# A change to a kernel

A Trainium2 kernel in raw Bass. Each change is traced through the code before it is run; then its result is given, and at the end why.

## The inputs

From the reference program:

~~~python
D_MODEL = 1024
BATCH = 1
SEQ = 512
DEPTH = 2
DEC_BATCH = 8
DEC_SEQ = 1
PAST_LEN = 1024
PAGE_SIZE = 128
N_MIXERS = 2
N_NSA_LAYERS = (DEPTH + 1) // 2
N_SSM_LAYERS = DEPTH // 2
N_HEADS = 16
HEAD_DIM = 64
N_KV_HEADS = 4
GROUP = N_HEADS // N_KV_HEADS
CMP_BLOCK = 32
CMP_STRIDE = 16
CMP_RATIO = CMP_BLOCK // CMP_STRIDE
SEL_BLOCK = 64
TOP_N = 16
WINDOW = 512
Q_CHUNK = 64
ROPE_THETA = 10000.0
Q_W = N_HEADS * HEAD_DIM
KV_W = N_KV_HEADS * HEAD_DIM
IN_W = Q_W + 6 * KV_W + 3 * N_HEADS
SSM_GROUP = 16
SSM_GROUPS = D_MODEL // SSM_GROUP
SSM_STATE = 64
D_FF = 4 * D_MODEL
EPS = 1e-6
NEG = -1e30
FORCE = 1e9
kernel_name = 'nsa_s5_hybrid_decoder_step'
~~~

The reference program's inputs, by name, type and shape:

~~~text
x_prompt: float32 [1, 512, 1024]
x_sample: float32 [8, 1, 1024]
cache_kv_cmp: float32 [1, 80, 128, 2, 4, 64]
cache_kv_sel: float32 [1, 80, 128, 2, 4, 64]
cache_kv_win: float32 [1, 8, 512, 2, 4, 64]
state_ssm: float32 [1, 8, 2, 64, 64]
page_table: int32 [8, 8]
norm_g: float32 [2, 4, 1024]
mlp_w1: float32 [2, 1024, 4096]
mlp_w2: float32 [2, 4096, 1024]
nsa_w_in: float32 [1, 1024, 2608]
nsa_w_o: float32 [1, 1024, 1024]
nsa_cmp_w1: float32 [1, 2, 2048, 64]
nsa_cmp_w2: float32 [1, 2, 64, 64]
nsa_cmp_pe: float32 [1, 2, 32, 64]
s5_a_re: float32 [1, 64, 64]
s5_a_im: float32 [1, 64, 64]
s5_log_dt: float32 [1, 64]
s5_b_re: float32 [1, 64, 64, 16]
s5_b_im: float32 [1, 64, 64, 16]
s5_c_re: float32 [1, 64, 16, 64]
s5_c_im: float32 [1, 64, 16, 64]
s5_d: float32 [1, 1024]
s5_w_glu: float32 [1, 1024, 1024]
s5_b_glu: float32 [1, 1024]
~~~

## The kernel

This version passes the check below. Parts that the changes do not touch are left out, as marked.

~~~python
from contextlib import ExitStack, contextmanager
import numpy as np
import concourse.bass as bass
from concourse import mybir
F32 = mybir.dt.float32
I32 = mybir.dt.int32
ACT = mybir.ActivationFunctionType
ALU = mybir.AluOpType
AX = mybir.AxisListType
P = 128
D = 1024
SEQ = 512
NB = 8
T = SEQ + NB
HALF = T // 2
KD = D // P
QT = SEQ // P
DFF = 4 * D
KF = DFF // P
NH, HD, NKV, GRP = 16, 64, 4, 4
KVW = NKV * HD
ROW = 2 * KVW
PAST, PAGE = 1024, 128
NPAGE = PAST // PAGE
POOL_PAGES = (5 * NB * NPAGE + 3) // 4
WIN = 512
# ... lines 27 to 30 left out
NCP = NSUBP - 1
# ... lines 32 to 37 left out
G, CH, NS = 64, 16, 64
GP = G // 2
L = 8
NCH = SEQ // L
# ... lines 42 to 61 left out
    seen = np.broadcast_to(cend <= qpos, (P, GRP, QT, NCP))
# ... lines 63 to 79 left out
        self.psum = ctx.enter_context(nc.psum_tensor("psum", [P, 8, 512], F32))
    def buf(self, name, shape, dt=F32, ctx=None):
        return (ctx or self.ctx).enter_context(self.nc.sbuf_tensor(name, shape, dt))
    def sem(self, name):
        self.sems.append(self.nc.alloc_semaphore(name=name))
        return self.sems[-1]
# ... lines 86 to 93 left out
def stage_inputs(c):
    nc, ps = c.nc, c.psum
# ... lines 96 to 99 left out
    with ExitStack() as mine:
# ... lines 101 to 103 left out
        with nc.Block() as block:
# ... lines 105 to 125 left out
            def _(pe):
# ... lines 127 to 144 left out
                nc.tensor.transpose(ps[:, 5, 2 * P:2 * P + 2 * KD], d_rows[:], c.ident[0:2 * KD, 0:2 * KD]).then_inc(turned, 1)
            @block.vector
            def _(dve):
# ... lines 148 to 158 left out
                nc.vector.tensor_copy(c.al[:], ps[:, 5, 0:2 * P].rearrange("p (i x) -> p i x", i=2)[:, :, 0:G + GP]).then_inc(kept, 1)
                nc.vector.tensor_copy(c.cols[:], ps[:, 5, 2 * P:2 * P + 2 * KD]).then_inc(kept, 1)
def rms_parts(c, name, src, sq, rs, src_ready=lambda eng: None):
    nc, ps = c.nc, c.psum
    squared, added, summed, rooted, ready = (c.sem(f"{name}_{x}") for x in ("squared", "added", "summed", "rooted", "ready"))
    rs = rs[:]
    def act_part(act):
        src_ready(act)
        for k in range(KD):
            if k >= 4:
                act.wait_ge(added, k - 3)
            nc.scalar.activation(sq[:, 3 if k == 0 else (k - 1) % 3, :], src[:, k, :], ACT.Square).then_inc(squared, 1)
# ... lines 171 to 173 left out
    def pe_part(pe):
        pe.wait_ge(added, KD - 1)
        for h in range(2):
            mm = nc.tensor.matmul(ps[:, h, 0:HALF], c.ones[:], sq[:, 3, h * HALF:(h + 1) * HALF], start=True, stop=True)
        mm.then_inc(summed, 1)
    def dve_part(dve):
        src_ready(dve)
        for k in range(1, KD):
            dve.wait_ge(squared, k + 1)
            if k >= 2:
                dve.wait_ge(added, k - 1)
            nc.vector.tensor_add(sq[:, 3, :], sq[:, 3, :], sq[:, (k - 1) % 3, :]).then_inc(added, 1)
        dve.wait_ge(summed, 1)
        dve.wait_ge(rooted, 2)
        nc.vector.reciprocal(rs, rs).then_inc(ready, 1)
        dve.wait_ge(ready, 1)
    return act_part, pe_part, dve_part
def norm_parts(c, name, src, dst, layer, which, sq, rs):
    nc = c.nc
    act_part, pe_part, rms_dve = rms_parts(c, name, src, sq, rs)
    done = c.sem(f"{name}_done")
    def dve_part(dve):
        rms_dve(dve)
        for k in range(KD):
            col = (layer * 4 + which) * KD + k
            nc.vector.scalar_tensor_tensor(dst[:, k, :], src[:, k, :], c.g_cols[:, col:col + 1], rs[:],
                                           ALU.mult, ALU.mult).then_inc(done, 1)
    return act_part, pe_part, dve_part, done
# ... lines 202 to 216 stand in the diff
CK = 8
NG = 512
class Linear:
# ... lines 220 to 235 left out
    def evacuated(self, eng):
        for sem in self.last:
            eng.wait_ge(sem, 4 + 8 * self.groups // len(self.last))
    def run(self, x, evac, before=None, after=None, then=None, side=None):
        c, nc, ps = self.c, self.c.nc, self.c.psum
        name, kt, nchunk, per, filled, freed = self.name, self.kt, self.nchunk, self.per, self.filled, self.freed
        w, body = c.w, per * nchunk
        with ExitStack() as mine:
            act_evac, dve_evac, self.last = evac(c, name, filled, freed, per, self.groups // per, mine)
            with nc.Block() as block:
                @block.sync
                def _(sp):
                    for j in range(self.ahead, self.loads):
                        if j >= 2:
                            self.wait_read(sp, j - 2)
                        self.load(sp, j)
                    if then is not None:
                        for j in range(2):
                            self.wait_read(sp, self.loads - 2 + j)
                            then.load(sp, j)
                        then.ahead = 2
                @block.tensor
                def _(pe):
                    if before is not None:
                        before[1](pe)
                    pe.sem_inc(freed[0], 4)
                    pe.sem_inc(freed[1], 4)
                    with pe.Fori(0, self.groups // per) as it:
                        for j in range(body):
                            s, chunk = j % 2, j % nchunk
                            pe.wait_ge(self.landed[s], it * (16 * body // 2) + 16 * (j // 2 + 1))
                            for k in range(CK):
# ... lines 268 to 270 left out
                                for m in range(NG // P):
                                    for h in range(2):
                                        bank = m * 2 + h
# ... lines 274 to 285 left out
                def _(act):
                    if before is not None:
                        before[0](act)
                    if side is not None:
                        side[0](act)
                    act_evac(act)
                    if after is not None:
                        after[0](act)
                @block.vector
                def _(dve):
                    if before is not None:
                        before[2](dve)
                    if side is not None:
                        side[1](dve)
                    dve_evac(dve)
                    if after is not None:
                        after[2](dve)
                if after is not None:
                    @block.gpsimd
                    def _(pool):
                        if side is not None:
                            side[2](pool)
                        after[3](pool)
def evac_copy(dst):
    def make(c, name, filled, freed, per, iters, mine):
        nc, ps = c.nc, c.psum
# ... lines 312 to 322 left out
        nc, ps = c.nc, c.psum
        squared = c.sem(f"{name}_squared")
        tmp = c.buf(f"{name}_relu", [P, 4, HALF], ctx=mine)
# ... lines 326 to 342 left out
    nc, ps = c.nc, c.psum
# ... lines 344 to 348 left out
            def _(pe):
                for i in range(2 * (QT + 1)):
                    t, kk = i // 2, i % 2
                    n = rows_of(t)
                    if i >= 4:
                        pe.wait_ge(kept, i - 3)
                    for k in range(4):
                        mm = nc.tensor.transpose(ps[0:n, i % 4, k * P:(k + 1) * P],
                                                 c.hT[:, kk * 4 + k, t * P:t * P + n], c.ident[:])
                    mm.then_inc(turned, 1)
            @block.vector
            def _(dve):
                for i in range(2 * (QT + 1)):
                    t, kk = i // 2, i % 2
                    n = rows_of(t)
                    dve.wait_ge(turned, i + 1)
                    nc.vector.tensor_copy(yr[0:n, t, kk * 512:kk * 512 + 512], ps[0:n, i % 4, :]).then_inc(kept, 1)
            @block.sync
            def _(sp):
                for t in range(QT + 1):
                    sp.wait_ge(kept, 2 * t + 2)
                    dst = c.dram["y_prompt"][0, t * P:(t + 1) * P, :] if t < QT else c.dram["y_sample"][:, 0, :]
                    sp.dma_start(dst, yr[0:rows_of(t), t, :]).then_inc(out, 16)
                sp.wait_ge(out, 16 * (QT + 1))
# ... lines 373 to 378 left out
        lin.run(x, evac, after=residual_parts(c, f"mix_out{layer}", y, layer, 1, sq, rs, lin.evacuated), then=up)
# ... lines 380 to 384 left out
        up.run(c.xT, evac_sq_relu(hid), before=norm_parts(c, f"mlp_in{layer}", c.hT, c.xT, layer, 2, sq, rs), then=down)
# ... lines 386 to 388 left out
def stage_project(c, norm):
    nc, ps = c.nc, c.psum
# ... lines 391 to 396 left out
    t1_sem, link, gated, written = c.sem("proj_t1"), c.sem("proj_link"), c.sem("proj_gate_exp"), c.sem("proj_written")
    with ExitStack() as mine:
        w = c.buf("proj_w", [P, 2, KD, NG], ctx=mine)
        wg = c.buf("proj_gate_w", [P, KD, 3 * NH], ctx=mine)
        tmp = c.buf("proj_tmp", [P, T], ctx=mine)
# ... lines 402 to 405 left out
        with nc.Block() as block:
# ... lines 407 to 505 left out
            def _(dve):
# ... lines 507 to 525 left out
                for b in range(3):
                    for t in range(QT + 1):
                        n = rows_of(t)
                        dve.wait_ge(freed, nq + b * (QT + 1) + t + 1)
                        if b == 0:
                            dve.sem_inc(roped, 1)
# ... lines 532 to 554 left out
    c.cmp_w_ready, c.cmp_landed = c.sem("cmp_w_ready"), [c.sem(f"cmp_landed{s}") for s in range(RQ)]
# ... lines 556 to 564 left out
def compress_first_loads(c, sp):
    for kv in range(2):
        w = c.dram["nsa_cmp_w1"][0, kv].rearrange("(r t d) e -> r d t e", r=2, d=HD)
        for r in range(2):
            for copy in range(2):
                sp.dma_start(c.cmp_w1[copy * HD:(copy + 1) * HD, kv, :, r], w[r]).then_inc(c.cmp_w_ready, 16)
        for d in range(2):
            sp.dma_start(c.cmp_w2[:, kv, d], c.dram["nsa_cmp_w2"][0, kv]).then_inc(c.cmp_w_ready, 16)
# ... lines 573 to 575 left out
def stage_compress(c):
    nc, ps = c.nc, c.psum
    units, quads = NB // 2 + 1, 4
    steps = 2 * units
    w_ready, landed, pe_turned = c.cmp_w_ready, c.cmp_landed, c.sem("cmp_pe_turned")
    raw, w1, w2, pe_rows = c.cmp_raw, c.cmp_w1, c.cmp_w2, c.cmp_pe_rows
    turned, kept, summed = c.sem("cmp_turned"), [c.sem("cmp_kept_dve"), c.sem("cmp_kept_act")], c.sem("cmp_summed")
    quad_read = c.sem("cmp_quad_read")
# ... lines 584 to 589 stand in the diff
        bias = c.buf("cmp_bias", [P, 2], ctx=mine)
        tmp = c.buf("cmp_tmp", [HD, 2, 512], ctx=mine)
        gel = c.buf("cmp_gelu", [HD, 2, 512], ctx=mine)
# ... lines 593 to 595 left out
        first = [min(n for n, x in enumerate(turns) if x[0] == i) for i in range(steps)] + [len(turns)]
        def wait_kept(eng, n):
            for e in range(2):
                if (n + 1 - e) // 2 > 0:
                    eng.wait_ge(kept[e], (n + 1 - e) // 2)
        def empty(eng, copy, n):
            i, q, hp = turns[n]
            if n == first[i] + n % 2 and i >= 2:
                eng.wait_ge(summed, i - 1)
            eng.wait_ge(turned, n + 1)
            w = 4 * PAGE // STRIDE
# ... lines 607 to 612 stand in the diff
                    if g >= RQ:
                        sp.wait_ge(quad_read, g - RQ + 1)
# ... lines 615 to 620 stand in the diff
                for kv in range(2):
                    for a in range(2 * STRIDE):
                        mm = nc.tensor.matmul(ps[0:HD, 7, 64 + kv:65 + kv], w1[0:HD, kv, a % STRIDE, a // STRIDE, :],
                                              pe_cols[:, kv * 2 * STRIDE + a:kv * 2 * STRIDE + a + 1],
                                              start=(a == 0), stop=(a == 2 * STRIDE - 1))
                    mm.then_inc(bias_done, 1)
                def tail(i):
                    kv = i % 2
# ... lines 629 to 644 left out
                def turn(n):
                    i, q, hp = turns[n]
                    u, kv = divmod(i, 2)
# ... lines 648 to 653 left out
                    for j in range(4):
                        src = quad_slot(c, g)[:, j, cols] if u < units - 1 else c.kv[:, j, 0, cols]
                        mm = nc.tensor.transpose(ps[:, n % 3, j * P:(j + 1) * P], src, c.ident[:])
                    mm.then_inc(turned, 1)
                    if u < units - 1 and kv == 1 and hp == 1:
                        pe.wait_ge(turned, n + 1)
                        pe.sem_inc(quad_read, 1)
# ... lines 661 to 672 left out
                for i in range(steps + 1):
                    done = 0
                    here = range(first[i], first[i + 1]) if i < steps else range(0)
                    for k, n in enumerate(here):
                        turn(n)
                        if i >= 1:
# ... lines 679 to 681 left out
                            done = upto
# ... lines 683 to 689 left out
            def _(act):
                def finish(i):
                    kv = i % 2
# ... lines 693 to 700 left out
                    for z in range(2):
                        bank = ps[HD:P, 3 + i % 2 * 2 + z, 0:2 * nb * per].rearrange("p (a b n) -> p a b n", a=2, b=nb)
# ... lines 703 to 708 left out
                    nc.scalar.activation(gel[:, i % 2, 0:cols], tmp[:, i % 2, 0:cols], ACT.Gelu_apprx_tanh).then_inc(gelued, 1)
                for i in range(steps):
                    for n in range(first[i], first[i + 1]):
                        if n % 2 == 1:
                            empty(act, nc.scalar.copy, n)
                    if i >= 1:
                        finish(i - 1)
# ... lines 716 to 721 stand in the diff
                nc.vector.tensor_copy(bias[HD:P, :], ps[0:HD, 7, 64:66]).then_inc(bias_kept, 1)
                def copy_out(i):
                    u, kv = divmod(i, 2)
                    nq, nb, per, nk = shape_of(i)
                    dve.wait_ge(out_filled, i + 1)
                    bank = ps[:, 7, :]
                    if kv == 0:
                        v = bank[:, 0:NKV * nb * nk].rearrange("p (h b n) -> p h b n", h=NKV, b=nb)
# ... lines 730 to 737 left out
                    elif u == units - 1:
                        nc.vector.tensor_copy(c.vcp[0:nk, :], bank[0:nk, 0:KVW]).then_inc(out_kept, 1)
                    else:
                        nc.vector.tensor_copy(c.vcs[0:nk, 2 * u:2 * u + 2, :],
                                              bank[0:nk, :].rearrange("p (b x) -> p b x", b=2)).then_inc(out_kept, 1)
                def add(i):
# ... lines 744 to 746 left out
                    for z in range(2):
                        bank = ps[0:HD, 3 + i % 2 * 2 + z, 0:2 * nb * per].rearrange("p (a b n) -> p a b n", a=2, b=nb)
# ... lines 749 to 762 left out
def stage_prompt_attention(c):
    nc, ps = c.nc, c.psum
    turned, kept = c.sem("att_k_turned"), c.sem("att_k_kept")
    with ExitStack() as mine:
        kT = c.buf("att_kT", [P, 2, NKV, SEQ], ctx=mine)
        pcT = c.buf("att_pcT", [NCP, NH, SEQ], ctx=mine)
        with nc.Block() as block:
            @block.tensor
            def _(pe):
                for n in range(4):
                    kind, a = divmod(n, 2)
                    for t in range(QT):
                        mm = nc.tensor.transpose(ps[:, n, t * P:(t + 1) * P], c.kv[:, t, 1 + kind, a * P:(a + 1) * P], c.ident[:])
                    mm.then_inc(turned, 1)
            @block.vector
            def _(dve):
                for n in range(4):
                    kind, a = divmod(n, 2)
                    dve.wait_ge(turned, n + 1)
                    for to in range(2):
                        nc.vector.tensor_copy(kT[to * HD:(to + 1) * HD, kind, 2 * a, :], ps[0:HD, n, :]).then_inc(kept, 1)
            @block.scalar
            def _(act):
                for n in range(4):
                    kind, a = divmod(n, 2)
                    act.wait_ge(kept, 2 * (n + 1))
                    for to in range(2):
                        nc.scalar.copy(kT[to * HD:(to + 1) * HD, kind, 2 * a + 1, :], ps[HD:P, n, :])
        scored, masked, least_d, subbed, exped, scaled = (c.sem(f"attc_{x}") for x in ("scored", "masked", "least", "sub", "exp", "scaled"))
# ... lines 792 to 797 left out
            def wide(x):
                return x.unsqueeze(2).to_broadcast([P, GRP * QT, NCP])
# ... lines 800 to 859 left out
                def _(act):
                    n = 0
                    for h in range(NKV + 1):
                        if h < NKV:
                            act.wait_ge(subbed, h + 1)
                            s = sc[:, h % 2].rearrange("p g t k -> p (g t k)")
                            nc.scalar.activation(s, s, ACT.Exp, scale=-1.0).then_inc(exped, 1)
                        if h >= 1:
                            for g in range(GRP):
                                act.wait_ge(turned_p, n + 1)
                                nc.scalar.copy(pcT[:, n, :], ps[0:NCP, 4 + n % 3, :]).then_inc(kept_p, 1)
                                n += 1
        scored, lowered, exped, recip, scaled, turned_u, kept_u, unit_mul = (
            c.sem(f"att_{x}") for x in ("scored", "lowered", "exped", "recip", "scaled", "turned", "kept", "read"))
# ... lines 874 to 876 left out
        with ExitStack() as here:
# ... lines 878 to 883 left out
            with nc.Block() as block:
                @block.tensor
                def _(pe):
# ... lines 887 to 901 left out
                    def values(n):
                        head, kind, i = unit(n)
                        hp, par = head // 2, head % 2
# ... lines 905 to 924 left out
                def _(dve):
                    for n in range(NU + 1):
                        if n < NU:
                            head, kind, i = unit(n)
# ... lines 929 to 934 left out
                        if n >= 1:
                            m = n - 1
                            head, kind, i = unit(m)
# ... lines 938 to 942 left out
                            nc.vector.tensor_scalar(pr[:, m % 4, 0:w], pr[:, m % 4, 0:w], tot[:, m % 4:m % 4 + 1], gate,
                                                    ALU.mult, ALU.mult).then_inc(scaled, 1)
                @block.scalar
                def _(act):
                    def keep(n):
                        head, kind, i = unit(n)
# ... lines 949 to 954 left out
                    def keep_o(hp):
                        act.wait_ge(o_filled, 4 * (hp + 1))
                        nc.scalar.copy(c.oT[:, hp, 0:SEQ], ps[:, 6 + hp % 2, :]).then_inc(o_kept, 1)
                    for n in range(NU + LAG + 3):
                        if n < NU:
                            head, kind, i = unit(n)
# ... lines 961 to 965 left out
                            keep(n - LAG)
                        if n >= LAG_PV and (n - LAG_PV) % (4 * QT) == 4 * QT - 1:
                            keep_o((n - LAG_PV) // (4 * QT))
# ... lines 969 to 1007 stand in the diff
    win = c.dram["cache_kv_win"][0].rearrange("b (c t) s h d -> b t c (s h d)", t=P)
    win_out = c.dram["kv_win_sample"][0].rearrange("b t s h d -> b t (s h d)")
# ... lines 1010 to 1013 left out
    link, exped, a_ready = c.sem("sa_link"), c.sem("sa_exp"), c.sem("sa_exp_ready")
    imp_in, imp_out, p_turn, p_kept, o_done, o_kept, o_rows = (
        c.sem(f"sa_{x}") for x in ("imp_in", "imp_out", "p_turned", "p_kept", "o_done", "o_kept", "o_rows"))
    with ExitStack() as mine:
        raw = c.buf("sa_raw", [P, RS, NC_S, KVW], ctx=mine)
        def wait_landed(eng, n):
            eng.wait_ge(landed[n % RS], 16 * (NPAGE + 1) * (n // RS + 1))
# ... lines 1021 to 1033 left out
        with nc.Block() as block:
            @block.sync
            def _(sp):
                for n in range(2 * NB):
                    kv, b = divmod(n, NB)
# ... lines 1039 to 1053 left out
            def _(pool):
                for n in range(2 * NB):
                    kv, b = divmod(n, NB)
                    s, cols = n % RS, slice(kv * KVW, (kv + 1) * KVW)
                    wait_landed(pool, n)
                    pool.dma_start(win_out[b, 0:P - 1, cols], raw[1:P, s, NKC, :]).then_inc(written[s], 16)
                    pool.dma_start(win_out[b, P - 1:WIN - 1, cols].rearrange("(c t) x -> t c x", t=P),
                                   raw[:, s, NKC + 1:, :]).then_inc(written[s], 16)
                for s in range(RS):
                    pool.wait_ge(written[s], 32 * len(range(s, 2 * NB, RS)))
# ... lines 1064 to 1154 left out
            def _(dve):
# ... lines 1156 to 1193 left out
                nc.vector.tensor_scalar(s_cmp[:], s_cmp[:], c.gates_s[:, 0:1], None, ALU.mult).then_inc(a_ready, 1)
# ... lines 1195 to 1213 left out
                for kv2 in range(2):
                    for par in range(2):
                        for a in range(2):
                            for bg in range(2):
                                src = ps[kv2 * HD:(kv2 + 1) * HD, 3, (bg * 2 + a) * P:(bg * 2 + a + 1) * P]\
                                    .rearrange("p (q a v j r) -> p a v r j q", a=4, v=2, j=2, r=2)
                                nc.vector.tensor_copy(c.oT[par * HD:(par + 1) * HD, a * 4 + kv2 * 2:a * 4 + kv2 * 2 + 2, SEQ + bg * 4:SEQ + bg * 4 + 4],
                                                      src[:, a, kv2, par]).then_inc(o_kept, 1)
def stage_nsa(c):
    with ExitStack() as outer:
# ... lines 1224 to 1227 left out
        c.kv = c.buf("kv", [P, QT + 1, 3, ROW], ctx=outer)
        c.gates = c.buf("gates", [P, QT + 1, 3 * NH], ctx=outer)
        c.gates_s = c.buf("gates_s", [P, 3], ctx=outer)
        c.qz = c.buf("qz", [P, 2, 2, NB, P], ctx=outer)
        c.knT = c.buf("knT", [P, 2, 2, NB], ctx=outer)
        c.oT = c.xT
        with ExitStack() as queries:
            c.qT = c.buf("qT", [P, KD, T], ctx=queries)
            c.qrT = c.buf("qrT", [P, KD, T], ctx=queries)
# ... lines 1237 to 1243 stand in the diff
        stage_sample_attention(c)
MAGIC = 1.5 * 2.0 ** 23
# ... lines 1246 to 1251 stand in the diff
    out = []
    for _ in range(parts - 1):
        m, e = np.frexp(x)
# ... lines 1255 to 1258 left out
class Chain:
    def __init__(self, c, eng, name):
        self.eng, self.sem, self.n = eng, c.sem(name), 0
    def __call__(self, ins):
        self.n += 1
        ins.then_inc(self.sem, 1)
        self.eng.wait_ge(self.sem, self.n)
def complex_axpy(eng, link, out, x, table, t, u):
    n, w = x.shape[2], x.shape[3]
    def wide(i):
        return table[:, i].unsqueeze(2).to_broadcast([P, n, w])
    link(eng.tensor_mul(t, x, table[:, 0].unsqueeze(1).unsqueeze(3).to_broadcast([P, 2, n, w])))
    link(eng.tensor_mul(u[:, 0], x[:, 1], wide(2)))
    link(eng.tensor_mul(u[:, 1], x[:, 0], wide(1)))
    link(eng.tensor_add(t, t, u))
# ... lines 1274 to 1281 stand in the diff
    c.pw = flat[:, 0:n_pw].rearrange("p (i e x) -> p i e x", i=2, e=L + 1)
    c.bbx = flat[:, n_pw:n_pw + n_bbx].rearrange("p (g x) -> p g x", g=G)
    c.bby = flat[:, n_pw + n_bbx:n_pw + n_bbx + G * CH].rearrange("p (g x) -> p g x", g=G)
    c.a1p = c.buf("a1p", [P, 3, GP], ctx=keep)
    c.a8p = c.buf("a8p", [P, 3, SUP, GP], ctx=keep)
    def parts(mine):
        def buf(name, shape, dt=F32):
            return c.buf("sd_" + name, shape, dt, ctx=mine)
        s1, s2, s3, s4 = (buf(f"s{i}", [P, A_COLS]) for i in range(4))
# ... lines 1291 to 1296 stand in the diff
        def act_part(act):
            log_dt = dram["s5_log_dt"]
            act.dma_start(dt[:, 0:G], log_dt.to_broadcast([P, G])).then_inc(dt_loaded, 16)
            for i, name in enumerate(("s5_b_re", "s5_b_im")):
# ... lines 1301 to 1304 left out
            for w in range(2):
                half = slice(w * NS, (w + 1) * NS)
                nc.scalar.activation(dt[half, G:], dt[half, 0:G].rearrange("p (q w) -> p w q", w=2)[:, w], ACT.Exp).then_inc(act_sem, 1)
            act.wait_ge(act_sem, 2)
            nc.scalar.activation(dt[:, 0:G], dt[:, 0:G], ACT.Exp).then_inc(act_sem, 1)
# ... lines 1310 to 1313 left out
        def dve_part(dve):
# ... lines 1315 to 1319 left out
            for shift, out in ((0.0, s2), (0.25, s3)):
# ... lines 1321 to 1323 left out
                src = z[:, 1]
                for part in split(TWO_PI, 3):
                    link(ve.scalar_tensor_tensor(out[:], s1[:], -part, src, ALU.mult, ALU.add))
                    src = out[:]
# ... lines 1328 to 1333 left out
            src = z[:, 0]
            for part in split(float(np.log(2.0)), 3):
                link(ve.scalar_tensor_tensor(s4[:], s1[:], -part, src, ALU.mult, ALU.add))
                src = s4[:]
# ... lines 1338 to 1377 left out
            dve.sem_inc(pw_ready, 1)
        def pool_part(pool):
# ... lines 1380 to 1390 left out
            link(ve.tensor_sub(c.bby, c.bby, tmp_p[:]))
            pair = slice(G, A_COLS)
            link(ve.tensor_copy(c.a1p[:, 0:2], pw[:, :, 1, pair]))
            link(ve.tensor_copy(c.a8p[:, 0:2, 0], pw[:, :, L, pair]))
            for j in range(1, SUP):
# ... lines 1396 to 1398 left out
                link(ve.tensor_sub(out[:, 0], q1[:], q2[:]))
                link(ve.tensor_mul(q1[:], x[:, 0], y[:, 1]))
                link(ve.tensor_mul(q2[:], x[:, 1], y[:, 0]))
# ... lines 1402 to 1407 stand in the diff
    nc, ps = c.nc, c.psum
    dram = c.dram
# ... lines 1410 to 1427 stand in the diff
        with nc.Block() as block:
            @block.sync
            def _(sp):
                for i, name in enumerate(("s5_c_re", "s5_c_im")):
# ... lines 1432 to 1437 stand in the diff
                sp.wait_ge(k_written, 64)
# ... lines 1439 to 1494 stand in the diff
                    mm = nc.tensor.matmul(ps[32 * q:32 * q + 32, j // 4, j % 4 * P:(j % 4 + 1) * P], bbx[:, g],
                                          c.mx[:, g, 0:L].rearrange("p e c -> p (e c)"), start=True, stop=True)
                    if g % 16 == 15:
                        mm.then_inc(k_done, 1)
            @block.vector
            def _(dve):
                link = Chain(c, dve, "st_link")
                ve = nc.vector
                norm[2](dve)
# ... lines 1504 to 1527 stand in the diff
                        ins = ve.tensor_copy(kz[32 * q:32 * q + CH, 4 * j:4 * j + 4, (L - 1) * CH:],
                                             ps[32 * q:32 * q + CH, j, :].rearrange("p (g x) -> p g x", g=4))
                    ins.then_inc(k_kept, 1)
def stage_ssm(c):
    nc, ps = c.nc, c.psum
    dram = c.dram
    sent, back = [c.sem(f"ss_u_sent{e}") for e in range(L)], c.sem("ss_u_back")
    cleared, laid = c.sem("ss_cleared"), c.sem("ss_laid")
# ... lines 1536 to 1538 left out
    with ExitStack() as mine:
        def buf(name, shape, ctx=mine):
            return c.buf("ss_" + name, shape, ctx=ctx)
# ... lines 1542 to 1544 left out
        with ExitStack() as here:
            xc = buf("xc", [P, L, KD, COLS], here)
            srow = buf("state_rows", [GP, 2 * NB, P], here)
            with nc.Block() as block:
                @block.vector
                def _(dve):
                    nc.vector.memset(xc[:, :, :, NCH:], 0.0).then_inc(cleared, 1)
                    dve.wait_ge(cleared, 1)
# ... lines 1553 to 1559 left out
                    for k in range(KD):
                        for par in range(2):
                            dve.wait_ge(xd, k + 1)
                            src = ps[0:NS, k % 3 * 2:k % 3 * 2 + 2, 0:4 * COLS].rearrange("p b (q w x) -> p b q w x", q=2, w=2)
# ... lines 1564 to 1567 left out
                def _(act):
                    for k in range(KD):
                        for par in range(2):
                            act.wait_ge(xk, k + 1)
                            src = ps[NS:P, k % 3 * 2:k % 3 * 2 + 2, 0:4 * COLS].rearrange("p b (q w x) -> p b q w x", q=2, w=2)
                            for b in range(2):
                                ins = nc.scalar.copy(x[par * NS:(par + 1) * NS, 1, k * 4 + b * 2:k * 4 + b * 2 + 2, :], src[:, b, :, par, :])
                        ins.then_inc(cleared, 1)
                @block.sync
                def _(sp):
                    sp.dma_start(srow[:], dram["state_ssm"][0].rearrange("b i (q w) n -> q (b i) (w n)", w=2)).then_inc(s_in, 16)
                    for e in range(L):
                        sp.wait_ge(laid, e + 1)
                        sp.dma_start(c.scratch_u[:, e], xc[:, e].rearrange("p k x -> p (k x)")).then_inc(sent[e], 16)
                    for e in range(L):
                        sp.wait_ge(sent[e], 16)
                        sp.dma_start(ut[e * CH:(e + 1) * CH].rearrange("p (g k) x -> p g (k x)", k=KD),
                                     c.scratch_u.rearrange("(g c) e x -> e c g x", c=CH)[e]).then_inc(back, 16)
                @block.tensor
                def _(pe):
                    pe.wait_ge(s_in, 16)
                    for i in range(2 * NB):
                        mm = nc.tensor.transpose(ps[:, 7, i * GP:(i + 1) * GP], srow[:, i, :], c.ident[0:GP, 0:GP])
                    mm.then_inc(s_turned, 1)
                    pe.wait_ge(back, 16 * L)
                    for k in range(KD):
                        if k >= 3:
                            pe.wait_ge(cleared, 1 + k - 2)
                        for g in range(8):
                            mm = nc.tensor.matmul(ps[:, k % 3 * 2 + g // 4, g % 4 * COLS:(g % 4 + 1) * COLS],
                                                  c.wb[:, k * 8 + g, :], ut[:, g * KD + k, :], start=True, stop=True)
                        mm.then_inc(xd, 1)
# ... lines 1600 to 1615 left out
                def _(dve):
                    carry(dve, nc.vector, Chain(c, dve, "ss_link"), 0, DVE_PAIRS)
                @block.gpsimd
                def _(pool):
                    carry(pool, nc.gpsimd, Chain(c, pool, "ss_pool_link"), DVE_PAIRS, GP)
                @block.sync
                def _(sp):
                    for e in range(L):
                        sp.dma_start(c.wb[e * CH:(e + 1) * CH], c.scratch_k[:, :, e * CH:e * CH + P].rearrange("g c x -> c g x")).then_inc(t_in, 16)
        hx_done, y_done, y_kept, y_sent = c.sem("ss_hx_done"), c.sem("ss_y_done"), c.sem("ss_y_kept"), c.sem("ss_y_sent")
        y_back, skipped, st_done = [c.sem(f"ss_y_back{i}") for i in range(2)], c.sem("ss_skipped"), c.sem("ss_st_done")
        st_kept, st_out, zeroed, hi_done = c.sem("ss_st_kept"), c.sem("ss_st_out"), c.sem("ss_zeroed"), c.sem("ss_hx_im_done")
# ... lines 1628 to 1680 left out
                def _(act):
                    for k in range(KD):
                        if k >= 4:
                            act.wait_ge(y_sent, 16 * L * (k // 2 - 1))
                        for h in range(2):
                            act.wait_ge(y_done, 2 * k + h + 1)
                            nc.scalar.copy(yt[:, k // 2 % 2, h * 4:h * 4 + 4, k % 2, :],
                                           ps[:, k % 2 * 2 + h, 0:4 * HCOLS].rearrange("p (g x) -> p g x", g=4)).then_inc(y_kept, 1)
# ... lines 1689 to 1716 left out
    done = c.sem("gelu_done")
    with nc.Block() as block:
        @block.scalar
        def _(act):
            for k in range(KD):
                nc.scalar.activation(dst[:, k, :], src[:, k, :], ACT.Gelu_apprx_tanh).then_inc(done, 1)
def evac_glu(dst, y, bias):
    def make(c, name, filled, freed, per, iters, mine):
        nc, ps = c.nc, c.psum
        gated = c.sem(f"{name}_gated")
        tmp = c.buf(f"{name}_sig", [P, 4, HALF], ctx=mine)
# ... lines 1728 to 1750 left out
        c.wb = c.buf("wb", [P, G, P], ctx=tables)
        c.mx = c.buf("mx", [P, G, L + 1, CH], ctx=tables)
# ... lines 1753 to 1758 left out
        c.ident = c.buf("ident", [P, P])
# ... lines 1760 to 1771 left out
        c.hT = c.buf("hT", [P, KD, T])
# ... lines 1773 to 1806 left out
def kernel(**inputs):
# ... lines 1808 to 1811 left out
    for name, value in [*inputs.items(), *constants().items()]:
        a = np.ascontiguousarray(value)
        arrays[f"in_{name}"] = a
        dram[name] = nc.dram_tensor(f"in_{name}", a.shape, mybir.dt.from_np(a.dtype), kind="ExternalInput").ap()
    for name, shape in OUTPUTS:
        dram[name] = nc.dram_tensor(f"out_{name}", shape, F32, kind="ExternalOutput").ap()
# ... lines 1818 to 1820 left out
~~~

## The check

Each version is built for the chip and then run in the instruction-level simulator with its race detector on. The run must end, and the outputs must be finite and agree with the reference within bounds. A version can fail by a data race, a semaphore race, a deadlock, NaN or inf, wrong values, a read of memory that it has not written, or a refusal by the build. The simulator fills memory that was never written with NaN and refuses most reads of bytes that still belong to an earlier tile. The race detector takes semaphore waits and drains, with what follows from them, as order. Queue order serves between TensorE's matmuls and transposes, except in the row-tile case below; on another engine it does not order a compute instruction's write after an earlier compute instruction's read, whatever the distance. It also counts as data races, when nothing orders them, two engines on one PSUM bank and 32-partition quadrant, reads included; two matmuls from different row tiles of one tiling mode into one bank and quadrant; and two Pool instructions in which different Q7 cores both read or both write the same 16 partitions, the cores being counted from each operand's start partition. A wait on an engine's compute instruction covers its earlier compute instructions. Most reads of SBUF or PSUM bytes last written under another tensor's name are refused, padding included.

## Change 1, to the kernel above

~~~diff
--- before.py
+++ after.py
@@ -202,15 +202,20 @@
 def residual_parts(c, name, y, layer, which, sq, rs, src_ready):
     nc = c.nc
     act_part, pe_part, rms_dve = rms_parts(c, name, y, sq, rs, src_ready)
-    scaled, done = c.sem(f"{name}_scaled"), c.sem(f"{name}_done")
+    scaled, done, done_dve = c.sem(f"{name}_scaled"), c.sem(f"{name}_done_pool"), c.sem(f"{name}_done_dve")
     def dve_part(dve):
         rms_dve(dve)
         for k in range(KD):
             col = (layer * 4 + which) * KD + k
             nc.vector.scalar_tensor_tensor(y[:, k, :], y[:, k, :], c.g_cols[:, col:col + 1], rs[:],
                                            ALU.mult, ALU.mult).then_inc(scaled, 1)
+            if k % 2 == 1 and k > 1:
+                dve.wait_ge(scaled, k)
+                nc.vector.tensor_add(c.hT[:, k - 1, :], c.hT[:, k - 1, :], y[:, k - 1, :]).then_inc(done_dve, 1)
+        dve.wait_ge(scaled, KD)
+        nc.vector.tensor_add(c.hT[:, KD - 1, :], c.hT[:, KD - 1, :], y[:, KD - 1, :]).then_inc(done_dve, 1)
     def pool_part(pool):
-        for k in range(KD):
+        for k in (0, 1, 3, 5):
             pool.wait_ge(scaled, k + 1)
             nc.gpsimd.tensor_add(c.hT[:, k, :], c.hT[:, k, :], y[:, k, :]).then_inc(done, 1)
     return act_part, pe_part, dve_part, pool_part
@@ -584,6 +589,7 @@
     shifted, added, gelued = c.sem("cmp_shifted"), c.sem("cmp_added"), c.sem("cmp_gelued")
     out_filled, out_kept, bias_done, pe_kept = (c.sem(f"cmp_{x}") for x in ("out_filled", "out_kept", "bias_done", "pe_kept"))
     bias_kept = c.sem("cmp_bias_kept")
+    queries_pool, new_keys_pe, new_keys_dve = sample_query_parts(c)
     with ExitStack() as mine:
         xt = c.buf("cmp_xt", [P, 2, STRIDE, 2 * P], ctx=mine)
         pe_cols = c.kcp[0:HD].rearrange("p h n -> p (h n)")[:, 0:4 * STRIDE]
@@ -607,6 +613,9 @@
             at = hp * shape_of(i)[0] * w + q * w
             copy(xt[:, i % 2, :, at:at + w], ps[:, n % 3, :].rearrange("p (x t) -> p t x", t=STRIDE)).then_inc(kept[n % 2], 1)
         with nc.Block() as block:
+            @block.gpsimd
+            def _(pool):
+                queries_pool(pool)
             @block.sync
             def _(sp):
                 for g in range(2, NB * NPAGE // 4):
@@ -615,6 +624,7 @@
                     load_quad(c, sp, g)
             @block.tensor
             def _(pe):
+                new_keys_pe(pe)
                 pe.wait_ge(w_ready, 16 * 13)
                 nc.tensor.transpose(ps[0:HD, 7, 0:4 * STRIDE], pe_rows[:], c.ident[0:4 * STRIDE, 0:4 * STRIDE]).then_inc(pe_turned, 1)
                 pe.wait_ge(pe_kept, 1)
@@ -716,6 +726,7 @@
                 finish(steps - 1)
             @block.vector
             def _(dve):
+                new_keys_dve(dve)
                 dve.wait_ge(pe_turned, 1)
                 nc.vector.tensor_copy(pe_cols, ps[0:HD, 7, 0:4 * STRIDE]).then_inc(pe_kept, 1)
                 dve.wait_ge(bias_done, 2)
@@ -969,39 +980,36 @@
 NKC = PAST // P
 NWC = WIN // P
 NC_S = NKC + NWC
-def stage_sample_queries(c):
+def sample_query_parts(c):
     nc, ps = c.nc, c.psum
     cleared, put, gates_out, k_turned = c.sem("sq_cleared"), c.sem("sq_put"), c.sem("sq_gates"), c.sem("sq_k_turned")
     k_kept = c.sem("sq_k_kept")
-    with nc.Block() as block:
-        @block.vector
-        def _(dve):
-            nc.vector.memset(c.qz[:], 0.0).then_inc(cleared, 1)
-            dve.wait_ge(cleared, 1)
-            for which, src in enumerate((c.qT, c.qrT)):
-                flat = c.qz[:, which].rearrange("p a b x -> p a (b x)")
-                for t in range(KD):
-                    a, kv2 = t // 4, t // 2 % 2
-                    for par in range(2):
-                        h = 2 * t + par
-                        base = flat[kv2 * HD:(kv2 + 1) * HD, a, :]
-                        dst = bass.AP(base.tensor, base.offset + h, [list(base.ap[0]), [P + NH, NB]])
-                        nc.vector.tensor_copy(dst, src[par * HD:(par + 1) * HD, t, SEQ:T]).then_inc(put, 1)
-            dve.wait_ge(k_turned, 1)
-            nc.vector.tensor_copy(c.knT[:], ps[:, 0, 0:4 * NB].rearrange("p (w a b) -> p w a b", w=2, a=2)).then_inc(k_kept, 1)
-        @block.tensor
-        def _(pe):
-            for which in range(2):
-                for a in range(2):
-                    mm = nc.tensor.transpose(ps[:, 0, (which * 2 + a) * NB:(which * 2 + a + 1) * NB],
-                                             c.kv[0:NB, QT, 1 + which, a * P:(a + 1) * P], c.ident[0:NB, 0:NB])
-            mm.then_inc(k_turned, 1)
-        @block.sync
-        def _(sp):
-            for b in range(NB):
-                sp.dma_start(c.gates_s[b * NH:(b + 1) * NH, :],
-                             c.gates[b:b + 1, QT, :].rearrange("o (h w) -> o h w", w=3)).then_inc(gates_out, 16)
-            sp.wait_ge(gates_out, 16 * NB)
+    def pool_part(pool):
+        for b in range(NB):
+            pool.dma_start(c.gates_s[b * NH:(b + 1) * NH, :],
+                           c.gates[b:b + 1, QT, :].rearrange("o (h w) -> o h w", w=3)).then_inc(gates_out, 16)
+        nc.gpsimd.memset(c.qz[:], 0.0).then_inc(cleared, 1)
+        pool.wait_ge(cleared, 1)
+        for which, src in enumerate((c.qT, c.qrT)):
+            flat = c.qz[:, which].rearrange("p a b x -> p a (b x)")
+            for t in range(KD):
+                a, kv2 = t // 4, t // 2 % 2
+                for par in range(2):
+                    h = 2 * t + par
+                    base = flat[kv2 * HD:(kv2 + 1) * HD, a, :]
+                    dst = bass.AP(base.tensor, base.offset + h, [list(base.ap[0]), [P + NH, NB]])
+                    nc.gpsimd.tensor_copy(dst, src[par * HD:(par + 1) * HD, t, SEQ:T]).then_inc(put, 1)
+        pool.wait_ge(gates_out, 16 * NB)
+    def pe_part(pe):
+        for which in range(2):
+            for a in range(2):
+                mm = nc.tensor.transpose(ps[:, 7, 128 + (which * 2 + a) * NB:128 + (which * 2 + a + 1) * NB],
+                                         c.kv[0:NB, QT, 1 + which, a * P:(a + 1) * P], c.ident[0:NB, 0:NB])
+        mm.then_inc(k_turned, 1)
+    def dve_part(dve):
+        dve.wait_ge(k_turned, 1)
+        nc.vector.tensor_copy(c.knT[:], ps[:, 7, 128:128 + 4 * NB].rearrange("p (w a b) -> p w a b", w=2, a=2)).then_inc(k_kept, 1)
+    return pool_part, pe_part, dve_part
 def stage_sample_attention(c):
     nc, ps = c.nc, c.psum
     sel_pages = c.dram["cache_kv_sel"][0].rearrange("g t s h d -> g t (s h d)")
@@ -1237,7 +1245,6 @@
             compress_ctx = queries.enter_context(ExitStack())
             compress_buffers(c, compress_ctx)
             stage_project(c, norm_parts(c, "nsa_in", c.hT, c.xT, 0, 0, c.qrT[:, 0:4], c.qrT[:, 4]))
-            stage_sample_queries(c)
             stage_compress(c)
             compress_ctx.close()
             stage_prompt_attention(c)
@@ -1246,6 +1253,8 @@
 TWO_PI = 2.0 * np.pi
 COLS = NCH + 2 * NB
 HCOLS = NCH + NB
+DVE_GROUPS = 42
+C_BANKS = (2, 3, 4, 7)
 DVE_PAIRS = 21
 A_COLS = G + GP
 def split(x, parts):
@@ -1274,8 +1283,10 @@
     link(eng.tensor_add(out, out, t))
 def ssm_side(c, keep):
     nc, dram = c.nc, c.dram
+    c.scratch_v = nc.dram_tensor("scratch_v", (P, KD, 8 * P), F32, kind="Internal").ap()
     dt_loaded, b_loaded, act_sem, cos_sem = c.sem("sd_dt_loaded"), c.sem("sd_b_loaded"), c.sem("sd_act"), c.sem("sd_cos")
     trig, pw_ready = c.sem("sd_trig"), c.sem("sd_powers_ready")
+    v_out = [c.sem(f"sd_v_out{i}") for i in range(2)]
     c.ut = c.buf("ut", [P, G, COLS], ctx=keep)
     flat = c.ut[:].rearrange("p g x -> p (g x)")
     n_pw, n_bbx = 2 * (L + 1) * A_COLS, G * 2 * CH
@@ -1291,6 +1302,7 @@
         ki, z, dt, f = buf("ki", [P, A_COLS], I32), buf("z", [P, 2, A_COLS]), buf("dt", [P, A_COLS]), buf("f", [P, 2, G])
         bx, by, tmp_p = buf("bx", [P, G, CH]), buf("by", [P, G, CH]), buf("tmp", [P, G, CH])
         q1, q2 = buf("q1", [P, GP]), buf("q2", [P, GP])
+        v = buf("v", [P, 2, 8, L, CH])
         pw, al = c.pw, c.al
         def wide(x, n=G):
             return x.unsqueeze(2).to_broadcast([P, n, CH])
@@ -1402,6 +1414,18 @@
                 link(ve.tensor_add(out[:, 1], q1[:], q2[:]))
             link(ve.tensor_scalar(c.a1p[:, 2], c.a1p[:, 1], -1.0, None, ALU.mult))
             link(ve.tensor_scalar(c.a8p[:, 2], c.a8p[:, 1], -1.0, None, ALU.mult))
+            for k in range(KD):
+                gs, slot = slice(k * 8, k * 8 + 8), v[:, k % 2]
+                if k >= 2:
+                    pool.wait_ge(v_out[k % 2], 16 * (k // 2))
+                link(ve.tensor_copy(slot[:, :, 0, :], c.bbx[:, gs, 0:CH]))
+                for e in range(1, L):
+                    link(ve.tensor_mul(slot[:, :, e, :], c.bbx[:, gs, 0:CH], wide(pw[:, 0, e, gs], 8)))
+                    link(ve.tensor_mul(tmp_p[:, 0:8], c.bby[:, gs], wide(pw[:, 1, e, gs], 8)))
+                    link(ve.tensor_add(slot[:, :, e, :], slot[:, :, e, :], tmp_p[:, 0:8]))
+                pool.dma_start(c.scratch_v[:, k], slot.rearrange("p g e c -> p (g e c)")).then_inc(v_out[k % 2], 16)
+            for i in range(2):
+                pool.wait_ge(v_out[i], 16 * KD // 2)
         return act_part, dve_part, pool_part
     return parts
 def stage_ssm_tables(c, norm):
@@ -1410,18 +1434,15 @@
     loaded, c_turned, c_kept = c.sem("st_loaded"), c.sem("st_c_turned"), c.sem("st_c_kept")
     v_kept = c.sem("st_v_kept")
     m_ready, k_done, k_kept, k_written = c.sem("st_m_ready"), c.sem("st_k_done"), c.sem("st_k_kept"), c.sem("st_k_written")
-    b_ready = c.sem("st_b_ready")
-    v_ready, v_turned = [c.sem("st_v_ready_pool"), c.sem("st_v_ready_dve")], [c.sem("st_v_turned_pool"), c.sem("st_v_turned_dve")]
-    v_order = [(0, 0), (1, 0), (2, 0), (3, 0), (5, 1), (4, 0), (6, 1), (7, 1)]
+    v_in, v_turned, zeroed = [c.sem(f"st_v_in{k}") for k in range(KD)], c.sem("st_v_turned"), c.sem("st_zeroed")
     with ExitStack() as mine:
         def buf(name, shape):
             return c.buf("st_" + name, shape, ctx=mine)
         crow = buf("c_rows", [P, KD, 2, 2, NS])
         cx, cy = buf("cx", [P, G, CH]), buf("cy", [P, G, CH])
-        bbx, bby, pw = c.bbx, c.bby, c.pw
+        bbx, pw = c.bbx, c.pw
         tmp = buf("tmp", [P, G, CH])
         kz = buf("kz", [P, G // 4, (2 * L - 1) * CH])
-        v = buf("v", [P, 2, 8, L, CH])
         tmp_p = c.y[:, 5:7].rearrange("p k t -> p (k t)")[:, 0:G * CH].rearrange("p (g c) -> p g c", c=CH)
         def wide(x, n=G):
             return x.unsqueeze(2).to_broadcast([P, n, CH])
@@ -1432,6 +1453,8 @@
                     cc = dram[name][0].rearrange("(k g) c n -> (g c) k n", k=KD)
                     sp.dma_start(crow[:, :, 0, i], cc).then_inc(loaded, 16)
                     sp.dma_start(crow[:, :, 1, 1 - i], cc).then_inc(loaded, 16)
+                for k in range(KD):
+                    sp.dma_start(c.wb[:, k * 8:(k + 1) * 8].rearrange("p g x -> p (g x)"), c.scratch_v[:, k]).then_inc(v_in[k], 16)
                 sp.wait_ge(k_kept, 4)
                 for q in range(4):
                     sp.dma_start(c.scratch_k.rearrange("(j q) c x -> q c j x", q=4)[q], kz[32 * q:32 * q + CH]).then_inc(k_written, 16)
@@ -1439,56 +1462,43 @@
             @block.scalar
             def _(act):
                 norm[0](act)
-                seen = [0, 0]
-                for k, who in v_order:
-                    for h in range(2):
-                        seen[who] += 1
-                        act.wait_ge(v_turned[who], seen[who])
-                        nc.scalar.copy(c.wb[:, k * 8 + h * 4:k * 8 + h * 4 + 4, :],
-                                       ps[:, 5 + h, :].rearrange("p (g x) -> p g x", g=4)).then_inc(v_kept, 1)
-            def make_v(eng, ve, link, k, who, done, t):
-                gs = slice(k * 8, k * 8 + 8)
-                if done >= 1:
-                    eng.wait_ge(v_turned[who], 2 * done)
-                link(ve.tensor_copy(v[:, who, :, 0, :], bbx[:, gs, 0:CH]))
-                for e in range(1, L):
-                    link(ve.tensor_mul(v[:, who, :, e, :], bbx[:, gs, 0:CH], wide(pw[:, 0, e, gs], 8)))
-                    link(ve.tensor_mul(t[:, 0:8], bby[:, gs], wide(pw[:, 1, e, gs], 8)))
-                    link(ve.tensor_add(v[:, who, :, e, :], v[:, who, :, e, :], t[:, 0:8]))
-                eng.sem_inc(v_ready[who], 1)
+                for n in range(2 * KD):
+                    act.wait_ge(v_turned, n + 1)
+                    nc.scalar.copy(c.wb[:, n * 4:n * 4 + 4, :], ps[:, 5 + n % 2, :].rearrange("p (g x) -> p g x", g=4)).then_inc(v_kept, 1)
+            def make_m(ve, link, g0, g1, t):
+                gs, n = slice(g0, g1), g1 - g0
+                link(ve.tensor_copy(c.mx[:, gs, 0, :], cx[:, gs]))
+                for e in range(1, L + 1):
+                    link(ve.tensor_mul(c.mx[:, gs, e, :], cx[:, gs], wide(pw[:, 0, e, gs], n)))
+                    link(ve.tensor_mul(t[:, gs], cy[:, gs], wide(pw[:, 1, e, gs], n)))
+                    link(ve.tensor_add(c.mx[:, gs, e, :], c.mx[:, gs, e, :], t[:, gs]))
             @block.gpsimd
             def _(pool):
                 link = Chain(c, pool, "st_pool_link")
-                ve = nc.gpsimd
-                link(ve.memset(kz[:], 0.0))
-                pool.sem_inc(b_ready, 1)
-                done = 0
-                for k, who in v_order:
-                    if who == 0:
-                        make_v(pool, ve, link, k, who, done, tmp_p)
-                        done += 1
+                nc.gpsimd.memset(kz[:], 0.0).then_inc(zeroed, 1)
+                pool.wait_ge(norm[3], KD)
+                pool.wait_ge(c_kept, 4)
+                make_m(nc.gpsimd, link, DVE_GROUPS, G, tmp_p)
+                pool.sem_inc(m_ready, 1)
             @block.tensor
             def _(pe):
-                norm[1](pe)
-                pe.wait_ge(norm[3], KD)
                 pe.wait_ge(loaded, 16 * 4)
                 for w in range(2):
                     for k in range(KD):
-                        mm = nc.tensor.transpose(ps[:, 1 + w * 2 + k // 4, k % 4 * P:(k % 4 + 1) * P],
+                        mm = nc.tensor.transpose(ps[:, C_BANKS[w * 2 + k // 4], k % 4 * P:(k % 4 + 1) * P],
                                                  crow[:, k, w].rearrange("p i n -> p (i n)"), c.ident[:])
                     mm.then_inc(c_turned, 1)
-                seen = [0, 0]
-                for n, (k, who) in enumerate(v_order):
-                    seen[who] += 1
-                    pe.wait_ge(v_ready[who], seen[who])
-                    for g in range(8):
-                        if g % 4 == 0 and n >= 1:
-                            pe.wait_ge(v_kept, 2 * n + g // 4 - 1)
-                        mm = nc.tensor.transpose(ps[:, 5 + g // 4, g % 4 * P:(g % 4 + 1) * P],
-                                                 v[:, who, g].rearrange("p e c -> p (e c)"), c.ident[:])
-                        if g % 4 == 3:
-                            mm.then_inc(v_turned[who], 1)
-                pe.wait_ge(m_ready, 1)
+                norm[1](pe)
+                for n in range(2 * KD):
+                    if n % 2 == 0:
+                        pe.wait_ge(v_in[n // 2], 16)
+                    if n >= 2:
+                        pe.wait_ge(v_kept, n - 1)
+                    for j in range(4):
+                        mm = nc.tensor.transpose(ps[:, 5 + n % 2, j * P:(j + 1) * P], c.wb[:, n * 4 + j, :], c.ident[:])
+                    mm.then_inc(v_turned, 1)
+                pe.wait_ge(norm[3], KD)
+                pe.wait_ge(m_ready, 2)
                 pe.wait_ge(c_kept, 4)
                 for g in range(G):
                     q, j = g % 4, g // 4
@@ -1504,24 +1514,15 @@
                 for w in range(2):
                     dve.wait_ge(c_turned, w + 1)
                     for h in range(2):
-                        dst, bank = (cx, cy)[w][:, h * 32:(h + 1) * 32], ps[:, 1 + w * 2 + h, :].rearrange("p (g c) -> p g c", c=CH)
+                        dst, bank = (cx, cy)[w][:, h * 32:(h + 1) * 32], ps[:, C_BANKS[w * 2 + h], :].rearrange("p (g c) -> p g c", c=CH)
                         if w == 0:
                             ve.tensor_scalar(dst, bank, c.sign[:, 0:1], None, ALU.mult).then_inc(c_kept, 1)
                         else:
                             ve.tensor_scalar(dst, bank, -1.0, None, ALU.mult).then_inc(c_kept, 1)
                 dve.wait_ge(c_kept, 4)
-                link(ve.tensor_copy(c.mx[:, :, 0, :], cx[:]))
-                for e in range(1, L + 1):
-                    link(ve.tensor_mul(c.mx[:, :, e, :], cx[:], wide(pw[:, 0, e, 0:G])))
-                    link(ve.tensor_mul(tmp[:], cy[:], wide(pw[:, 1, e, 0:G])))
-                    link(ve.tensor_add(c.mx[:, :, e, :], c.mx[:, :, e, :], tmp[:]))
+                make_m(ve, link, 0, DVE_GROUPS, tmp)
                 dve.sem_inc(m_ready, 1)
-                dve.wait_ge(b_ready, 1)
-                done = 0
-                for k, who in v_order:
-                    if who == 1:
-                        make_v(dve, ve, link, k, who, done, tmp)
-                        done += 1
+                dve.wait_ge(zeroed, 1)
                 for j in range(4):
                     dve.wait_ge(k_done, j + 1)
                     for q in range(4):
~~~

### Trace

1. The hunks, in order.
- `residual_parts`: `c.hT` adds for k = 2, 4, 6, 7 move to VectorE (`done_dve`); Pool keeps 0, 1, 3, 5.
- `stage_compress`: calls `sample_query_parts`; adds a Pool block, `new_keys_pe` and `new_keys_dve` at the heads of the PE and DVE streams.
- `sample_query_parts`: `c.qz` memset and copies move from VectorE to Pool; `gates_s` DMAs move to Pool; key transposes go to bank 7, columns 128 to 159.
- `stage_nsa`: the block `stage_sample_queries` is removed.
- Constants `DVE_GROUPS = 42`, `C_BANKS = (2, 3, 4, 7)`.
- `ssm_side`: DRAM `scratch_v`, `v_out[0..1]`, buffer `sd_v` [P, 2, 8, 8, 16], built on Pool and stored.
- `stage_ssm_tables`: `st_v` removed; `c.wb` loaded from `scratch_v` (`v_in[k]`) and transposed through banks 5, 6; `make_m` split between DVE and Pool; `norm[1](pe)` moved; `zeroed`, `m_ready` now 2.

2. Residual adds. At k = 3 `dve.wait_ge(scaled, 3)` covers the write of `y[:, 2]` before the add reads it; k = 5 adds slice 4 after `scaled` 5, k = 7 adds slice 6 after 7, and the tail adds slice 7 after `wait_ge(scaled, KD)` = 8. Is a slice missed or doubled? DVE has {2, 4, 6, 7}, Pool has {0, 1, 3, 5} with waits 1, 2, 4, 6: eight slices, once each, on disjoint bytes.

3. Bank 7 in `stage_compress`. PE issues four transposes into columns 128:136, 136:144, 144:152, 152:160 on all 128 partitions; the last increments `k_turned`. DVE runs `dve.wait_ge(k_turned, 1)`, then reads `ps[:, 7, 128:160]` and increments `k_kept`. PE goes on to `pe.wait_ge(w_ready, 16 * 13)`, a DMA semaphore, and then writes `ps[0:HD, 7, 0:4 * STRIDE]`, quadrants 0 and 1 of bank 7. Does anything order that write with the DVE read? The hunk prints every PE line between `new_keys_pe(pe)` and the transpose: only the `w_ready` wait, whose increments come from `compress_first_loads` and do not follow from `k_kept`. The DVE read is not after the transpose either, since its wait on `pe_turned` comes after the copy. The next PE wait, `pe_kept`, comes too late. The Trainium skill, "PSUM — Partial Sum Buffer", states that a TensorE write and a VectorE read on one bank and quadrant collide even at disjoint columns. The removed block ended before `stage_compress` began and used bank 0, so this pair is new: an unordered PSUM bank conflict.

4. Pool copies into `c.qz`. `pool.wait_ge(cleared, 1)` orders them after the memset. The destination starts at partition `kv2 * HD`, the source at `par * HD`. For which = 0: t = 0, par = 0 writes from 0 and reads from 0; t = 0, par = 1 writes from 0 and reads from 64; t = 2 (kv2 = 1) writes from 64 and reads from 0. Counting cores from each operand's start, partitions 0:64 are always cores 0 to 3 and partitions 64:128 are always met from start 64, among the copies. Do different cores meet on the same 16 partitions? The memset starts at 0, so core 4 writes partitions 64:80, against core 0 in the t = 2 copy, but the `cleared` wait separates those. Among the copies each half is always addressed from the same start, so the core numbering agrees and the copies do not conflict with each other. Columns: h + 144·b, last 15 + 144·7 = 1023, inside the 1024 of `(b x)`. Whether the build accepts a Pool copy with unequal start partitions the Trainium skill does not say; that stays open. The `gates_s` DMAs end at `wait_ge(gates_out, 128)`.

5. `sd_v` on Pool. Slot k % 2; k = 2 waits `v_out[0]` 16, k = 7 waits `v_out[1]` 48, which is stores 1, 3, 5. The final waits are `16 * KD // 2` = 64, four stores each. One store per semaphore is in flight. Each op passes `link`, so `dma_start` follows the last add's completion. `sd_v` takes 2·8·8·16·4 = 8192 bytes per partition; the total of the enclosing stage cannot be formed from the printed lines. The operands `c.bbx`, `c.bby` and `pw` start at partition 0, as does `slot`.

6. `c.wb` in place. Load k fills groups 8k to 8k+7; PE at n = 2k waits `v_in[k]` 16 and reads groups 4n to 4n+3. ACT overwrites those groups after `v_turned` n + 1, so the write follows the PE read. PE at n = 2 waits `v_kept` 1 before reusing bank 5; n = 15 waits 14, the copy of n = 13 from bank 6. `scratch_v` was complete at the final `v_out` waits of the earlier block.

7. C banks. `w * 2 + k // 4` gives banks 2, 3, 4, 7; the norm uses 0, 1 and the V turns 5, 6, so the early transposes touch no norm bank. DVE reads them after `c_turned` w + 1. The w = 0 reads of banks 2, 3 and the PE writes to 4, 7 are on different banks. The K matmuls write banks `j // 4` = 0 to 3 after `norm[3]` 8 and `c_kept` 4, which cover the earlier readers. Is there a cycle? DVE's norm needs `summed`, which PE gives after transposes that need only `loaded`; ACT finishes `norm[0]` before the V copies. No wait points back.

8. `make_m`. DVE writes groups 0:42 with `tmp`, Pool 42:64 with `tmp_p`, after `c_kept` 4. `tmp_p` is a view of `c.y[:, 5:7]` (1040 floats, 1024 used); Pool first waits `norm[3]` 8. The arguments of that norm are left out. `m_ready` gets one `sem_inc` from each engine after its last `link` wait, and PE waits for 2, the full count. `kz` copies follow `zeroed` 1.

9. Weighing. Steps 2 and 5 to 8 close on quoted waits. Two build risks are possible only: the Pool copies with unequal starts, and the 8 KiB of `sd_v`. The conflict of step 3 rests on printed lines and holds on every schedule, since no wait links the `c.knT` copy with the `pe_rows` transpose. It is met at the start of `stage_compress`, before the SSM stages. The forecast is a data race on PSUM bank 7.

Verdict before the run: it fails with a data race (chance of passing: 4 in 100).

### Result

The version failed with a data race.

~~~text
PsumBankConflict: PSUM bank conflict (core 0): DVE READ(psum) and the earlier PE WRITE(psum) both use PSUM bank 7, partitions 0-31, and nothing orders them: the earlier instruction is PE instruction #357 and engine DVE is only synchronized with PE instructions through #356.
Prior Instruction I-1998 :  PE Matmult wait:S[cmp_w_ready]>=208 out=[dt.float32@psum_set+3584:[[4096, 64], [1, 64]]] in=[dt.float32@ident_set:[[128, 64], [1, 64]], dt.float32@cmp_pe_rows_set:[[64, 64], [1, 64]]] start_tensor_calc=True stop_tensor_calc=True is_transpose=True tile_size=(64, 64) tile_position=(0, 0)  update:S[cmp_pe_turned]++1
Current Instruction I-3095 : DVE TensorCopy wait:S[sq_k_turned]>=1 out=[dt.float32@knT_set:[[32, 128], [1, 32]]] in=[dt.float32@psum_set+3712:[[4096, 128], [1, 32]]]  update:S[sq_k_kept]++1
~~~

## Trying a fix

Step 3 found this: the DVE read is the `c.knT` copy (`sq_k_turned`), and PE #357 is the `pe_rows` transpose (`cmp_pe_turned`), on bank 7, partitions 0-31. PE must wait for `k_kept` before leaving `pe_part`, which guards every later bank 7 write.

~~~diff
--- before.py
+++ after.py
@@ -1007,4 +1007,5 @@
                                          c.kv[0:NB, QT, 1 + which, a * P:(a + 1) * P], c.ident[0:NB, 0:NB])
         mm.then_inc(k_turned, 1)
+        pe.wait_ge(k_kept, 1)
     def dve_part(dve):
         dve.wait_ge(k_turned, 1)
~~~

The `c.knT` copy is the only increment of `k_kept`, so a count of 1 puts the `pe_rows` transpose after the read. DVE reaches that copy first in its stream and needs only `k_turned`, which PE raises before waiting, so no cycle forms. No space is added. What remains is what the first fault may have hidden in the simulator: the Pool copies with unequal operand starts, and the norm's left-out arguments against `tmp_p`. Chance of passing: 86 in 100.

The patched version passed the check.

The run confirms that `pe.wait_ge(k_kept, 1)` cures the fault; the patched version was not run on a chip. It gives up one overlap: the `pe_rows` transpose no longer starts before the `c.knT` copy ends. "PE must wait for `k_kept` before leaving `pe_part`" is too strict: the same wait just before that transpose would order the pair as well. The change's other parts stay.

## Why change 1 failed

The rule that decides the case, from the check's text and the Trainium skill, "PSUM — Partial Sum Buffer": two engines on one bank and quadrant, with nothing to order them, conflict even at disjoint columns, so columns 128 to 159 gave no protection.

On a chip an overlap raises `PSUM_COLLISION` (status 1004) and can give `c.knT` wrong data (not run).

The trace in hindsight. Step 3 decided it and holds: the right pair, the right bank, and the missing order.

The patched version adds one wait to the PE stream and leaves the rest of the change as it was. So the build accepts the Pool copies with unequal start partitions (step 4) and finds room for the 8192 bytes of `sd_v` (step 5): the two build risks of step 9 did not come true. The check also raises nothing there on steps 2 and 4 to 8. That settles nothing about the chip (not run). The trace named no second fault, and none showed.

Steps that rested on left-out lines: step 3 (one of the thirteen increments that the `w_ready` wait counts), step 5 (the space total), step 6 (where the `ssm_side` parts run), step 7 (the end of the norm's `act_part`) and step 8 (the norm's arguments behind `tmp_p`).

To carry over. When a PE write and its PSUM evacuation are folded into the head of another block, check what the other engines do in that block on the same bank and quadrant: each such access must be ordered with the evacuation, or go to another bank or quadrant, since disjoint columns do not separate two engines. One wait for the evacuation ahead of an engine's first such access serves its later ones too.
